# A change to a kernel

A Trainium2 kernel in raw Bass. Each change is traced through the code before it is run; then its result is given, and at the end why.

## The inputs

From the reference program:

~~~python
D_MODEL = 1024
BATCH = 1
SEQ = 256
DEPTH = 2
NORM_EPS = 1e-6
D_FF = 256 * ((8 * D_MODEL // 3 + 255) // 256)
CHUNK = 64
MIX_W = D_MODEL
M_DH = 64
M_W = MIX_W // 4
M_HEADS = M_W // M_DH
R_DH = 64
R_W = MIX_W // 4
R_HEADS = R_W // R_DH
ROPE_BASE = 10000.0
G_DH = 128
G_W = MIX_W - M_W - R_W
G_HEADS = G_W // G_DH
CONV_K = 4
IN_SIZES = (M_W, M_W, M_W, M_W, M_HEADS, M_HEADS,
            R_W, R_W, R_W, R_W,
            G_W, G_W, G_W, G_W, G_HEADS, G_HEADS)
IN_W = sum(IN_SIZES)
D_MIX = D_MODEL
GLA_HEADS = 4
GLA_WIDTH = D_MIX // 2
GLA_DV = GLA_WIDTH // GLA_HEADS
GLA_DK = GLA_DV // 2
GLA_GATE_RANK = 16
GLA_GATE_NORMALIZER = 16.0
SGU_WIDTH = D_MIX - GLA_WIDTH
SGU_GROUPS = 4
SGU_GROUP_DIM = SGU_WIDTH // SGU_GROUPS
SGU_WINDOW = 128
COL_Q = GLA_HEADS * GLA_DK
COL_K = GLA_HEADS * GLA_DK
COL_V = GLA_WIDTH
COL_R = GLA_WIDTH
COL_A = GLA_GATE_RANK
COL_SU = SGU_WIDTH
COL_SV = SGU_WIDTH
PEER_HEADS = 8
PEER_NKEYS = 128
PEER_TOPK = 16
PEER_DQ = 256
def setup_inputs(seed=0):
    out = dict(first_inputs(seed))
    for name, value in second_inputs(seed + 1).items():
        if name != "x":
            out[name + "_2"] = value
    return out
def setup_inputs(seed=0):
    import zlib
    import numpy as np
    out = dict(_drawn_inputs(seed))
    spreads = {}
    factors = {'m_i_bias': 64.0,
     'm_out_norm': 4.452,
     'r_out_norm': 4.469,
     'g_out_norm': 3.413,
     'ffn2_norm': 3.595,
     'b_gate_2': 4.482,
     'gla_norm_g_2': 7.229,
     'sgu_ln_g_2': 7.656,
     'sgu_ln_b_2': 18.335,
     'sgu_b_2': 17.37}
    for name, (base, spread) in spreads.items():
        noise = np.random.default_rng([zlib.crc32(name.encode()), seed]).standard_normal(out[name].shape)
        drawn = base * np.exp(spread * noise) if base else spread * noise
        out[name] = __import__('jax').numpy.asarray(drawn.astype(out[name].dtype))
    for name, factor in factors.items():
        out[name] = (out[name] * factor).astype(out[name].dtype)
    return out
~~~

## The kernel

This version passes the check below. Parts that the changes do not touch are left out, as marked.

~~~python
from contextlib import ExitStack
import numpy as np
import concourse.bass as bass
from concourse import mybir
F32 = mybir.dt.float32
U32 = mybir.dt.uint32
F32R = mybir.dt.float32r
F16 = mybir.dt.float16
ALU = mybir.AluOpType
ACT = mybir.ActivationFunctionType
AX_X = mybir.AxisListType.X
P = 128
D = 1024
T = 256
NB = T // P
DC = D // P
DEPTH = 2
D_FF = 2816
FT = D_FF // P
# ... lines 20 to 26 left out
EPS1 = 1e-6
# ... lines 28 to 38 left out
GATE_SCALE = 2.0 ** 15
GROUPS = P // 4
ROUND = 16 * TOPK
C_ID, C_TRI, C_ONE, C_IOTA = 0, 128, 256, 384
# ... lines 43 to 46 left out
P_ALOG = P_BIAS + 12
P_W16 = P_ALOG + 4
# ... lines 49 to 78 left out
    for part, stages in parts:
# ... lines 80 to 86 left out
def build_program(nc, x, stream, consts, consts1, levels, p1, p2, swt, wa, wgu, rows1, rows2, rows3, out):
    ctx = ExitStack()
    with ctx:
        def sem(name):
            return ctx.enter_context(nc.semaphore(name))
# ... lines 92 to 129 left out
        st = at("st", place, [P, 32])
# ... lines 131 to 134 left out
        w16 = at("w16", place + 224, [P, 2, 128], F32R)
# ... lines 136 to 139 left out
        ACC = [ctx.enter_context(nc.psum_tensor(f"acc{i}", [P, 512], F32)) for i in range(4)]
        ident = cst[:, C_ID:C_ID + 128]
# ... lines 142 to 155 left out
        xs = area(NB, D)
        y = area(NB, D)
        sil = area(2, T)
        prod = area(2, T)
        masks = area(LEVELS, P)
        def lvl(n):
# ... lines 162 to 167 stand in the diff
        mqk = area(4, T)
        cin = area(12, T + 4)
        cT = area(12, T)
        tok = area(NB, 1792)
# ... lines 172 to 260 left out
        job_done = sem("job_done")
# ... lines 262 to 264 left out
        first_in = sem("first_in")
        const_in = sem("const_in")
        x_in = [sem(f"x_in{b}") for b in range(NB)]
# ... lines 268 to 297 left out
        xsp_high = sem("xsp_high")
# ... lines 299 to 301 left out
        def ev(name):
            if name not in named:
                named[name] = sem(name)
            return named[name]
# ... lines 306 to 309 left out
        class Group:
            def __init__(self, part, name):
                self.k, self.j, self.u = BASE[part, name]
            def bank(self, q):
                return W[(self.k + q) % 4]
            def claim(self, pe, q, it=0):
                n = (self.k + q) // 4
                if n > 0:
                    pe.wait_ge(bank_free[(self.k + q) % 4], n + it)
            def ready(self, eng, q):
                eng.wait_ge(job_done, self.j + q + 1)
            def ready_unit(self, eng, i, it=0):
                eng.wait_ge(unit_done, self.u + i + 1 + it)
            def free(self, ins, q):
                ins.then_inc(bank_free[(self.k + q) % 4], 1)
            def freed(self, eng, q, it=0):
                eng.wait_ge(bank_free[(self.k + q) % 4], (self.k + q) // 4 + 1 + it)
            def unit(self, pe, i, it=0):
                n = self.u + i
                pe.wait_ge(low_done, n + 1 + it)
                return wsp[:, n % SPLIT, :, :]
        class Pairs(Group):
            def bank(self, c):
                return W[(self.k + c // 2) % 4][:, T * (c % 2):T * (c % 2) + T]
            def both(self, c):
                return W[(self.k + c // 2) % 4][:, :]
            def free(self, ins, c, n=1):
                ins.then_inc(bank_free[(self.k + c // 2) % 4], n)
            def freed(self, eng, c):
                eng.wait_ge(bank_free[(self.k + c // 2) % 4], (self.k + c // 2) // 4 + 1 + c % 2)
        def spills(slot):
            return len([j for j in range(U_FIRST, NKEYS) if j % 4 == slot])
        class Chain:
            def __init__(self, eng, semaphore):
                self.eng, self.sem, self.n = eng, semaphore, 0
            def __call__(self, ins):
                ins.then_inc(self.sem, 1)
                self.n += 1
                self.eng.wait_ge(self.sem, self.n)
        class Splitter:
            def __init__(self, eng, high):
                self.eng, self.high, self.next = eng, high, 0
            def one(self, n, it=0, body=6):
                src, dst = ring[:, n % RING, :], wsp[:, n % SPLIT, :, :]
                if self.high:
                    self.eng.wait_ge(slot_loaded[n % RING], 16 * (n // RING + 1) + (16 * body // RING) * it)
                    if n >= SPLIT:
                        self.eng.wait_ge(unit_done, n - SPLIT + 1 + body * it)
                    self.eng.activation(dst[:, 0, :], src, ACT.Copy).then_inc(high_done, 1)
                else:
                    self.eng.wait_ge(high_done, n + 1 + body * it)
                    self.eng.tensor_tensor(dst[:, 1, :], src, dst[:, 0, :].bitcast(F32), ALU.subtract)\
                        .then_inc(low_done, 1)
            def upto(self, n):
                while self.next <= min(n, UNITS - 1):
                    self.one(self.next)
                    self.next += 1
        TILES = 2 * DEPTH * FT
        acc_use = {}
        for l in range(DEPTH):
            for part in (f"ffn1{l}", f"mix1{l}", f"ffn2{l}"):
                acc_use[part] = len(acc_use)
        for l in range(DEPTH):
            for part in (f"mix2{l}", f"peer{l}s", f"peer{l}"):
                acc_use[part] = len(acc_use)
# ... lines 375 to 380 stand in the diff
        @block.sync
        def _(sp):
            sp.dma_start(h[:, 0, :], x[0:P, :]).then_inc(x_in[0], 16)
            sp.dma_start(h[:, 1, :], x[P:T, :]).then_inc(x_in[1], 16)
            sp.dma_start(cst[:, :], consts).then_inc(first_in, 16)
            sp.dma_start(pr1[:, :, :], p1.rearrange("l p n -> p l n")).then_inc(first_in, 16)
# ... lines 387 to 453 left out
                at_unit = V.u + ahead + NKEYS - 7
            loads(at_unit, UNITS)
            for b in range(NB):
                sp.wait_ge(ev("out_ready"), b + 1)
# ... lines 458 to 463 stand in the diff
                pool.wait_ge(ev("square_ready"), served[0])
                pool.tensor_tensor(a, a, mhalf.broadcast_to(a.shape), ALU.pow).then_inc(ev("rsqrt_ready"), 1)
        def pool_mix1(pool, step, part, l):
            serve(pool, st[:, 2:3])
            serve(pool, st[:, 3:4])
# ... lines 469 to 486 left out
        def _(pool):
# ... lines 488 to 490 left out
            step = Chain(pool, pool_step)
            step(pool.memset(back0, 0.0))
            pool.memset(eps1, EPS1)
            step(pool.memset(mhalf, -0.5))
# ... lines 495 to 500 stand in the diff
                    pool.dma_start(pr2[:, :, :], p2.rearrange("l p n -> p l n")).then_inc(const_in, 16)
                    pool.wait_ge(const_in, 48)
                    load_rows(rows2[0, 0], rows2[0, 1])
# ... lines 504 to 509 stand in the diff
            serve(pool, st[:, 3:4])
            serve(pool, moments[:, 0, 1:2])
            serve(pool, moments[:, 1, 1:2])
            for l in range(DEPTH):
# ... lines 514 to 543 left out
                with pool.Fori(0, POOL_LOWS // RING) as it:
                    for n in range(first, first + RING):
                        pool.wait_ge(high_done, n + 1 + RING * it)
                        dst = wsp[:, n % SPLIT, :, :]
                        pool.tensor_tensor(dst[:, 1, :], ring[:, n % RING, :], dst[:, 0, :].bitcast(F32), ALU.subtract)                            .then_inc(low_done, 1)
# ... lines 549 to 568 left out
        def _(pe):
# ... lines 570 to 594 left out
            def norm_xT(part, src, first, second, busy, between=None):
                G = Pairs(part, "xT")
                for q in range(4):
                    G.claim(pe, q)
                for _ in range(busy):
                    pe.matmul(G.both(6), lhsT=xsp[:, 0, 6, 0:128], rhs=xcs[:, 4, :, :].rearrange("p s t -> p (s t)"),
                              start=True, stop=True)
                for c in range(DC):
                    if c == 0:
                        pe.wait_ge(ev(first[0]), first[1])
                    elif c == DC // 2 and first[0] == "xs_ready":
                        pe.wait_ge(ev(first[0]), first[1] + 1)
                    pe.transpose(G.bank(c)[:, 0:128], src[:, 0, 128 * c:128 * c + 128], ident)
                if between is not None:
                    acc_claim(pe, between)
                    for _ in range(6):
                        pe.matmul(ACC[0][:, :], lhsT=xsp[:, 0, 6, 0:128],
                                  rhs=xcs[:, 4, :, :].rearrange("p s t -> p (s t)"), start=True, stop=True)
                for c in range(DC):
                    if c == 0:
                        pe.wait_ge(ev(second[0]), second[1])
                    elif c == DC // 2 and second[0] == "xs_ready":
                        pe.wait_ge(ev(second[0]), second[1] + 1)
# ... lines 618 to 623 stand in the diff
                for q in range(n):
                    c = first + q
                    G.claim(pe, q)
                    if q == 0:
                        pe.wait_ge(ev(count[0]), count[1])
                    for b in range(NB):
                        mm = pe.transpose(G.bank(q)[:, 128 * b:128 * b + 128], src[:, b, 128 * c:128 * c + 128], ident)
                    mm.then_inc(job_done, 1)
                return G
            def down_unit(G, i, act, first, last, it=0):
                w = G.unit(pe, i, it)
                for b in range(NB):
                    order = [(m, n) for n in range(2) for m in range(3)] if last else [(m, n) for m in range(3) for n in range(2)]
                    for m, n in order:
                        pa, pw = PARTS[m]
                        mm = pe.matmul(ACC[2 * b + n][:, :], lhsT=act[:, pa, 128 * b:128 * b + 128],
                                       rhs=w[:, pw, 512 * n:512 * n + 512],
                                       start=(first and m == 0), stop=(last and m == 2))
                        if last and m == 2 and n == 0:
                            mm.then_inc(ev("half_block"), 1)
# ... lines 644 to 651 stand in the diff
                    for m in range(2):
                        G.claim(pe, 2 * t + m, it)
                        wide_unit(G, i + m, G.bank(2 * t + m)[:, :], 6 * it, X if t == 0 and m == 0 else None)
                def down(t, first, last, it=0):
# ... lines 656 to 663 stand in the diff
                with pe.Fori(0, (FT - 4) // 2) as it:
                    for t in (3, 4):
                        gate_up(t, it)
                        down(t - 1, False, False, it)
                gate_up(FT - 1)
# ... lines 669 to 675 stand in the diff
                    for q in range(first, n):
                        G.claim(pe, q)
                        product_unit(G, q, G.bank(q)[:, 0:T])
                K = Group(part, "tok")
                def tokens(t):
                    g, i = t // 4, t % 4
                    if t == 0:
                        acc_claim(pe, part)
                    elif i == 0 and g >= 2:
# ... lines 685 to 696 left out
                pe.wait_ge(ev("w16_low"), l + 1)
# ... lines 698 to 702 left out
                mm.then_inc(job_done, 1)
# ... lines 704 to 710 left out
                mm.then_inc(job_done, 1)
# ... lines 712 to 720 left out
                pe.matmul(o[:, 20:24], lhsT=ones, rhs=cg[:, 1, 4:8], start=True, stop=True).then_inc(job_done, 1)
# ... lines 722 to 727 left out
                mm.then_inc(job_done, 1)
                def head_sums(name, sq_):
# ... lines 730 to 735 left out
                    mm.then_inc(job_done, 1)
# ... lines 737 to 739 left out
                def spread(name, src, first, n):
                    G = Group(part, name)
                    for q in range(2):
# ... lines 743 to 748 left out
                        mm.then_inc(job_done, 1)
# ... lines 750 to 757 left out
                mm.then_inc(job_done, 1)
# ... lines 759 to 763 left out
                mm.then_inc(job_done, 1)
                def pair_products(name, first):
                    G = Group(part, name)
                    for q in range(2):
# ... lines 768 to 774 left out
                        mm.then_inc(job_done, 1)
# ... lines 776 to 783 left out
                for half in range(2):
# ... lines 785 to 788 left out
                    mm.then_inc(job_done, 1)
# ... lines 790 to 792 left out
                def turn(n):
# ... lines 794 to 797 left out
                    for half in range(2):
# ... lines 799 to 808 left out
                        mm.then_inc(job_done, 1)
                def mul(n):
# ... lines 811 to 816 left out
                    for half in range(2):
# ... lines 818 to 823 left out
                        mm.then_inc(job_done, 1)
                def add(n):
# ... lines 826 to 830 left out
                    for pair in range(4):
                        for r in range(2):
# ... lines 833 to 840 left out
                            if pair == 3:
                                mm.then_inc(job_done, 1)
                def keys_values(n):
                    G = Group(part, f"gtr{n}")
                    for q in range(2):
# ... lines 846 to 851 left out
                        mm.then_inc(job_done, 1)
                def head_scores(name, qk, q0, k0, pair):
# ... lines 854 to 856 left out
                    for b in range(NB):
                        for i in (2 * pair, 2 * pair + 1):
# ... lines 859 to 862 left out
                            else:
                                pe.matmul(G.bank(i)[:, 256:384], lhsT=kh[:, 128:256], rhs=qh[:, 128:256],
                                          start=True, stop=True).then_inc(job_done, 1)
                def head_out(name, p, v, n, of):
                    G, scores = Group(part, name), Group(part, of)
                    for b in range(NB):
# ... lines 869 to 876 left out
                        mm.then_inc(job_done, 1)
# ... lines 878 to 911 left out
                for q in range(4):
# ... lines 913 to 917 left out
                    mm.then_inc(job_done, 1)
# ... lines 919 to 931 left out
                def heads(name, pairs):
# ... lines 933 to 938 left out
                    mm.then_inc(job_done, 1)
# ... lines 940 to 972 left out
            def mix2(part, l):
                X = norm_xT(part, h, ("ln_first", 2 * l + 1), ("ln_ready", 2 * l + 1), 20 if l else 41, part)
# ... lines 975 to 982 left out
                mm.then_inc(job_done, 1)
                S, G, QK4 = G, Group(part, "logg"), Group(part, "tt")
                for q in range(4):
                    QK4.claim(pe, q)
                    product_unit(QK4, q, QK4.bank(q)[:, 0:T])
                    if q == 0:
# ... lines 989 to 994 left out
                        mm.then_inc(job_done, 1)
# ... lines 996 to 1012 left out
                def diagonal():
# ... lines 1014 to 1018 left out
                    for m in range(2):
                        for b in range(NB):
                            for odd in range(2):
# ... lines 1022 to 1025 left out
                                if m and b:
                                    mm.then_inc(job_done, 1)
                def level_products(n):
# ... lines 1029 to 1032 left out
                    for m in range(2):
                        for b in range(NB if n < LEVELS else 1):
                            for odd in range(2):
# ... lines 1036 to 1043 left out
                                if m and (b or n == LEVELS):
                                    mm.then_inc(job_done, 1)
# ... lines 1046 to 1057 left out
                for b in range(NB):
# ... lines 1059 to 1065 left out
                    mm.then_inc(job_done, 1)
# ... lines 1067 to 1072 left out
                for b in range(NB):
# ... lines 1074 to 1077 left out
                    mm.then_inc(job_done, 1)
# ... lines 1079 to 1087 left out
            def peer(part, l):
                X = norm_xT(part, h, ("ln_first", 2 * l + 2), ("ln_ready", 2 * l + 2), 20, part + "s")
# ... lines 1090 to 1096 left out
                for b in range(NB):
                    for i in range(PH):
# ... lines 1099 to 1107 left out
                        if b and i % 2:
                            mm.then_inc(job_done, 1)
# ... lines 1110 to 1122 left out
                mm.then_inc(job_done, 1)
# ... lines 1124 to 1141 left out
                def value_unit(i, first, last, it=None):
                    n = 0 if it is None else it
                    pe.wait_ge(act_low, n * 6 + (TILES + NKEYS * l + i + 1))
                    down_unit(G, i, hsp[:, i % 2, :, :], first, last, 6 * n)
                value_unit(0, True, False)
                value_unit(1, False, False)
                with pe.Fori(0, 20) as it:
                    for q in range(6):
                        value_unit(2 + q, False, False, it)
                for q in range(122, 128):
# ... lines 1152 to 1160 stand in the diff
        @block.scalar
        def _(act):
            step = Chain(act, act_step)
            split = Splitter(act, True)
            def xsp_highs(part, name, gain, first=0, n=DC, dst=xsp):
                G = Group(part, name)
                for q in range(n):
                    c = first + q
                    G.ready(act, q)
                    act.activation(dst[:, 0, c, :], G.bank(q)[:, 0:T], ACT.Copy,
                                   scale=1.0 if gain is None else gain[:, c:c + 1]).then_inc(xsp_high, 1)
            def x_highs(part, gain):
                G = Pairs(part, "xT")
                for c in range(0, DC, 2):
                    G.ready(act, c + 1)
                    if gain is not None:
                        for d in (c, c + 1):
                            act.activation(xsp[:, 0, d, :], G.bank(d), ACT.Copy, scale=gain[:, d:d + 1]).then_inc(xsp_high, 1)
                    else:
                        act.activation(xsp[:, 0, c:c + 2, :], G.both(c).rearrange("p (c t) -> p c t", c=2), ACT.Copy)\
                           .then_inc(xsp_high, 2)
            def head_squares(G, q, d, waste, sums):
                for b in range(NB):
                    G.ready(act, q + b)
                    for i in range(4):
                        c = slice(d * i, d * i + d)
# ... lines 1187 to 1206 stand in the diff
                    act.wait_ge(ev("mean_ready"), NB * normed[0] + b + 1)
                    act.activation(xs[:, b, :], h[:, b, :], ACT.Square, bias=moments[:, b, 0:1], accum_out=st[:, b:b + 1])\
# ... lines 1209 to 1223 stand in the diff
                def high(t, it=0):
                    act.wait_ge(prod_done, tiles + t + 1 + 2 * it)
                    if t >= 2:
# ... lines 1227 to 1233 stand in the diff
                with act.Fori(0, (FT - 4) // 2) as it:
                    for t in (3, 4):
                        split.one(G.u + 3 * t, it)
                        split.one(G.u + 3 * t + 1, it)
                        gate(t, it)
                        split.one(G.u + 3 * t + 2, it)
                        high(t, it)
                split.next = G.u + 3 * (FT - 1)
                split.upto(G.u + 3 * FT - 2)
                gate(FT - 1)
                split.upto(G.u + 3 * FT - 1)
                high(FT - 1)
                split.upto(G.u + 3 * FT + 1)
            def mix1(part, l):
                squares(f"ffn1{l}")
                act.wait_ge(const_in, 48)
                act.activation(w16[:, 0, :], pr1[:, l, P_W16:P_W16 + 128], ACT.Copy).then_inc(ev("w16_high"), 1)
                x_highs(part, pr1[:, l, P_MIX:P_MIX + 8])
                def channel(name, q, tile):
# ... lines 1253 to 1257 left out
                    G.free(act.activation(cT[:, tile, :], src, ACT.Copy,
                                          scale=pr1[:, l, P_CONV + 4 * tile + 3:P_CONV + 4 * tile + 4]), q)
# ... lines 1260 to 1266 left out
                for q in range(4):
                    channel("ttk", q, 4 + q)
                    if q == 0:
# ... lines 1270 to 1273 left out
                        act.activation(bet, g16[:, :, 12:16], ACT.Exp, scale=-1.0).then_inc(ev("beta_exp"), 1)
                        act.activation(lsg[:, 2], lsg[:, 1], ACT.Ln, bias=1.0).then_inc(ev("gate_ln"), 1)
                for q in range(4):
                    channel("ttv", q, 8 + q)
                    if q == 1:
                        silu(1, 4)
                        act.wait_ge(ev("conv_silu"), 3 * l + 1)
                        act.activation(gsqk, cT[:, 4:8, :], ACT.Square).then_inc(ev("gsqk_ready"), 1)
# ... lines 1282 to 1302 left out
                act.activation(guard, guard, ACT.Exp, scale=-1.0).then_inc(ev("guard_ready"), 1)
                for n in range(2):
# ... lines 1305 to 1309 left out
                    if n == 0:
# ... lines 1311 to 1313 left out
                        act.activation(gsqq, cT[:, 0:4, :], ACT.Square).then_inc(ev("gsqq_ready"), 1)
# ... lines 1315 to 1350 left out
                def keys_values(n):
# ... lines 1352 to 1355 left out
                    for q in range(2):
# ... lines 1357 to 1359 left out
                        for b in range(NB):
                            act.activation(kbe[:, i, b, :], G.bank(q)[:, 128 * b:128 * b + 128], ACT.Copy,
                                           scale=kfac[:, b, i:i + 1])
                            ins = act.activation(vb[:, i, b, :], G.bank(q)[:, 256 + 128 * b:384 + 128 * b], ACT.Copy,
                                                 scale=bet[:, b, i:i + 1])
# ... lines 1365 to 1415 left out
                def out_squares(b):
                    G = Group(part, f"out{b}")
                    G.ready(act, 0)
                    for i in range(4):
                        c = slice(128 * i, 128 * i + 128)
                        ins = act.activation((hh, sq)[b][:, c], G.bank(0)[:, c], ACT.Square, scale=qn[:, b, i:i + 1],
                                             accum_out=ssq[:, b, i:i + 1])
# ... lines 1423 to 1432 left out
            def mix2(part, l):
                act.wait_ge(ev("wa_in"), 16 * (l + 1))
                act.activation(w16[:, 0, :], wa_sb.rearrange("p c n -> p (c n)"), ACT.Copy).then_inc(ev("wa_high"), 1)
# ... lines 1436 to 1440 left out
                for q in range(4):
                    split.upto(G.u + q + 2)
                    G.ready_unit(act, q)
                    G.free(act.activation(qkT[:, (q + 2) % 4, :], G.bank(q)[:, 0:T], ACT.Copy,
                                          scale=0.125 if q < 2 else 1.0), q)
# ... lines 1446 to 1451 left out
                def decays(m):
# ... lines 1453 to 1455 left out
                    act.activation(lv_e[:, m % 2], dff[:, m % 2], ACT.Exp, scale=1.0 / 16.0).then_inc(ev("lv_exp"), 1)
                def taken(g):
                    func, at = ((ACT.Copy, 0), (ACT.Silu, 512), (ACT.Gelu, 1536), (ACT.Gelu, 1024))[g]
                    K.ready_unit(act, 4 * g + 3)
                    for b in range(NB):
                        act.activation(tok2[:, b, at:at + 512], ACC[2 * (g % 2) + b][:, :], func).then_inc(tok_taken, 1)
# ... lines 1462 to 1481 left out
            def peer(part, l):
# ... lines 1483 to 1524 left out
                for q in range(U_FIRST, NKEYS):
# ... lines 1526 to 1534 left out
                    for g in range(groups_behind(q - 1), groups_behind(q)):
# ... lines 1536 to 1538 left out
                        act.activation(gates[:, :, 4 * g:4 * g + 4],
                                       ACC[g % 4][:, :].rearrange("p (t j) -> p j t", t=4), ACT.Copy,
                                       scale=1.0 / GATE_SCALE).then_inc(g_moved, 1)
# ... lines 1542 to 1564 left out
        def _(dve):
            step = Chain(dve, dve_step)
            ts, tt, stt = dve.tensor_scalar, dve.tensor_tensor, dve.scalar_tensor_tensor
            split = Splitter(dve, False)
            lows = [0]
            def xsp_lows(part, name, gain, first=0, n=DC, dst=xsp):
                G = Group(part, name)
                for q in range(n):
                    c = first + q
                    lows[0] += 1
                    dve.wait_ge(xsp_high, lows[0])
                    G.free(stt(dst[:, 1, c, :], G.bank(q)[:, 0:T], 1.0 if gain is None else gain[:, c:c + 1],
                               dst[:, 0, c, :].bitcast(F32), ALU.mult, ALU.subtract), q)
# ... lines 1578 to 1587 stand in the diff
                        G.free(tt(xsp[:, 1, c:c + 2, :], G.both(c).rearrange("p (c t) -> p c t", c=2),
                                  xsp[:, 0, c:c + 2, :].bitcast(F32), ALU.subtract), c, 2)
            norms = [0]
            root = [0]
            asked = [0]
            def rsqrt(ins):
# ... lines 1594 to 1604 stand in the diff
                dve.wait_ge(ev("rsqrt_ready"), asked[0])
            def rms(part, gain):
                rms_scale()
                for b in range(NB):
                    scaled()
# ... lines 1610 to 1624 stand in the diff
                G, i = last
                if b == 0:
                    blocks[0] += 1
                for n in range(2):
                    if n == 0:
                        dve.wait_ge(ev("half_block"), NB * (blocks[0] - 1) + b + 1)
                    elif b == 0:
                        dve.wait_ge(ev("first_block"), blocks[0])
                    else:
                        G.ready_unit(dve, i)
                    hs = h[:, b, 512 * n:512 * n + 512]
                    if sums:
                        ins = stt(hs, hs, scale_h, ACC[2 * b + n][:, :], ALU.mult, ALU.add,
                                  accum_out=st[:, 4 + 2 * b + n:5 + 2 * b + n])
                    else:
                        ins = stt(hs, ACC[2 * b + n][:, :], scale_acc, hs, ALU.mult, ALU.add)
# ... lines 1641 to 1659 stand in the diff
                    G.free(dve.tensor_reduce(usum, o[:, :].rearrange("p (s t) -> p t s", s=2), AX_X, ALU.add), 2 * t + 1)
                    G.freed(dve, 2 * t + 1, it)
                    dve.wait_ge(silu_done, tiles + t + 1 + 2 * it)
                    if tiles + t >= 2:
                        dve.wait_ge(act_low, tiles + t - 1 + 2 * it)
                    tt(prod[:, t % 2, :], usum, sil[:, t % 2, :], ALU.mult).then_inc(prod_done, 1)
                def low(t, it=0):
                    dve.wait_ge(prod_done, tiles + t + 1 + 2 * it)
                    dve.wait_ge(act_high, tiles + t + 1 + 2 * it)
                    tt(hsp[:, t % 2, 1, :], prod[:, t % 2, :], hsp[:, t % 2, 0, :].bitcast(F32), ALU.subtract)\
                        .then_inc(act_low, 1)
# ... lines 1671 to 1676 stand in the diff
                with dve.Fori(0, (FT - 4) // 2) as it:
                    for t in (3, 4):
# ... lines 1679 to 1695 stand in the diff
                    summed[0] += 1
                    dve.wait_ge(ev("head_sums"), summed[0])
                    ts(ss[:, b, :], ss[:, b, :], 1.0 / d, eps, ALU.mult, ALU.add).then_inc(ev("square_ready"), 1)
                for b in range(NB):
# ... lines 1700 to 1702 left out
                    dve.wait_ge(ev("rsqrt_ready"), asked[0])
# ... lines 1704 to 1707 left out
            def mix1(part, l):
# ... lines 1709 to 1747 left out
                tt(el, gl, cs[:, :, 4:8], ALU.subtract).then_inc(ev("gcols_ready"), 1)
# ... lines 1749 to 1759 left out
                def rsqrt_sums(name, dst, scale):
# ... lines 1761 to 1764 left out
                    ts(dst, dst, scale, scale * EPS1, ALU.mult, ALU.add).then_inc(ev("square_ready"), 1)
# ... lines 1766 to 1768 left out
                dve.wait_ge(ev("rsqrt_ready"), asked[0])
# ... lines 1770 to 1849 left out
                def subtract(n):
# ... lines 1851 to 1934 left out
                ts(ssm, ssm, 1.0 / 64, EPS1, ALU.mult, ALU.add).then_inc(ev("square_ready"), 1)
# ... lines 1936 to 1940 left out
                dve.wait_ge(ev("rsqrt_ready"), asked[0])
# ... lines 1942 to 1953 left out
                for b in range(NB):
                    summed[0] += 1
                    dve.wait_ge(ev("head_sums"), summed[0])
                    ts(ssq[:, b, :], ssq[:, b, :], 1.0 / 128, EPS1, ALU.mult, ALU.add).then_inc(ev("square_ready"), 1)
                for b in range(NB):
                    G = Group(part, f"out{b}")
                    asked[0] += 1
                    dve.wait_ge(ev("rsqrt_ready"), asked[0])
# ... lines 1962 to 1964 left out
                    G.free(tt(w, o, ssq[:, b, :].unsqueeze(2).broadcast_to([P, 4, 128]), ALU.mult), 0)
                    G.freed(dve, 0)
                    ins = tt(y_, w, g, ALU.mult)
                ins.then_inc(ev("y_ready"), 1)
# ... lines 1969 to 1975 stand in the diff
                for b in range(NB):
                    if part is None:
                        scaled()
                        ins = stt(h[:, b, :], h[:, b, :], st[:, 2 + b:3 + b], final_row, ALU.mult, ALU.mult,
                                  accum_out=st[:, 4 + 2 * b:5 + 2 * b])
                        step(ins)
                        ins = ts(moments[:, b, 0:1], st[:, 4 + 2 * b:5 + 2 * b], -1.0 / D, None, ALU.mult)
                    else:
                        add_block(b, last, 1.0, ALPHA, True)
                        if b == 0:
                            dve.wait_ge(ev("h_first"), blocks[0])
                        else:
                            h_added(dve, part)
# ... lines 1989 to 1991 left out
                if part is None:
                    dve.memset(st[:, 31:32], 0.0).then_inc(side_free, 1)
# ... lines 1994 to 2001 left out
                for b in range(NB):
# ... lines 2003 to 2007 left out
                    dve.wait_ge(ev("rsqrt_ready"), asked[0])
# ... lines 2009 to 2016 left out
                dve.memset(st[:, 31:32], 0.0).then_inc(rows_free, 1)
                dve.memset(st[:, 30:31], 0.0).then_inc(ev("ln_ready"), 1)
            def mix2(part, l):
# ... lines 2020 to 2080 left out
                dve.tensor_copy(st[:, 29:30], ident[:, 0:1]).then_inc(ev("at_ready"), 1)
# ... lines 2082 to 2098 left out
                ts(bag[:, :, 1:2], bag[:, :, 1:2], EPS2, None, ALU.add).then_inc(ev("square_ready"), 1)
# ... lines 2100 to 2104 left out
                dve.wait_ge(ev("rsqrt_ready"), asked[0])
# ... lines 2106 to 2108 left out
                dve.memset(st[:, 31:32], 0.0).then_inc(rows_free, 1)
# ... lines 2110 to 2125 left out
                dve.memset(st[:, 30:31], 0.0).then_inc(ev("y_ready"), 1)
# ... lines 2127 to 2138 left out
            def peer(part, l):
# ... lines 2140 to 2219 left out
                dve.memset(st[:, 31:32], 0.0).then_inc(acc_free, 1)
# ... lines 2221 to 2295 left out
                def low(j, it=0):
                    dve.wait_ge(act_high, it * 12 + (TILES + NKEYS * l + j + 1))
                    tt(hsp[:, j % 2, 1, :], arena[:, bass.ds(it * (12 * T) + j * T, T)],
                       hsp[:, j % 2, 0, :].bitcast(F32), ALU.subtract).then_inc(act_low, 1)
# ... lines 2300 to 2374 left out
def lay_out(v):
    units = np.empty((UNITS, P, 1024), np.float32)
    first = {n: u for n, (_, _, u) in BASE.items()}
    def put(part, name, a, i=0, step=1):
        u = first[part, name] + i
        units[u:u + step * (len(a) - 1) + 1:step] = a
    def ffn(part, gate, up, down):
        g, u, d = columns(gate), columns(up), down.reshape(FT, P, 1024)
        put(part, "ffn", g[:1], 0)
        put(part, "ffn", u[:1], 1)
        put(part, "ffn", g[1:], 2, 3)
        put(part, "ffn", u[1:], 3, 3)
        put(part, "ffn", d[:-1], 4, 3)
        put(part, "ffn", d[-1:], 3 * FT - 1)
# ... lines 2389 to 2452 left out
~~~

## The check

Each version is built for the chip and then run in the instruction-level simulator with its race detector on. The run must end, and the outputs must be finite and agree with the reference within bounds. A version can fail by a data race, a semaphore race, a deadlock, NaN or inf, wrong values, a read of memory that it has not written, or a refusal by the build. The simulator fills memory that was never written with NaN and refuses most reads of bytes that still belong to an earlier tile.

## Change 1, to the kernel above

~~~diff
--- before.py
+++ after.py
@@ -162,6 +162,7 @@
             return masks[:, n, :]
         gsum = xs[:, 0, 0:2 * T].rearrange("p (a t) -> p a t", a=2)
         usum = xs[:, 0, 2 * T:3 * T]
+        root_row = xs[:, 1, 0:T]
         mark = used[0]
         cst1 = area(C_N1)
         pr1 = area(DEPTH, P_N)
@@ -375,6 +376,15 @@
         def acc_claim(pe, part):
             if acc_use[part]:
                 pe.wait_ge(acc_free, acc_use[part])
+        def h_quarter(eng, before, b, n):
+            if before is None:
+                eng.wait_ge(x_in[b], 16)
+            elif n == 0:
+                eng.wait_ge(ev("h_half"), NB * acc_use[before] + b + 1)
+            elif b == 0:
+                eng.wait_ge(ev("h_first"), acc_use[before] + 1)
+            else:
+                h_added(eng, before)
         def h_added(eng, part):
             eng.wait_ge(acc_free, acc_use[part] + 1)
         block = ctx.enter_context(nc.Block())
@@ -458,6 +468,7 @@
                 sp.dma_start(out[P * b:P * b + P, :], h[:, b, :]).then_inc(stored, 16)
             sp.wait_ge(stored, 16 * NB)
         served = [0]
+        roots_at = {}
         def serve(pool, a, times=1):
             for _ in range(times):
                 served[0] += 1
@@ -495,6 +506,7 @@
             for l in range(DEPTH):
                 serve(pool, st[:, 2:3])
                 serve(pool, st[:, 3:4])
+                roots_at[f"ffn1{l}"] = served[0]
                 if l == 0:
                     pool.dma_start(masks, levels[LEVELS:2 * LEVELS].rearrange("n p t -> p n t")).then_inc(const_in, 16)
                     pool.dma_start(cst1, consts1).then_inc(const_in, 16)
@@ -504,6 +516,7 @@
                 pool_mix1(pool, step, f"mix1{l}", l)
                 serve(pool, st[:, 2:3])
                 serve(pool, st[:, 3:4])
+                roots_at[f"ffn2{l}"] = served[0]
             h_added(pool, f"mix1{DEPTH - 1}")
             pool.dma_start(final_row, rows1.partition_broadcast(P)).then_inc(side_in, 16)
             serve(pool, st[:, 2:3])
@@ -618,6 +631,18 @@
                     pe.transpose(G.bank(c)[:, 128:256], src[:, 1, 128 * c:128 * c + 128], ident)\
                       .then_inc(job_done, 1)
                 return G
+            def raw_xT(part, before):
+                G = Pairs(part, "xT")
+                for q in range(4):
+                    G.claim(pe, q)
+                for b in range(NB):
+                    for c in range(DC):
+                        if c % (DC // 2) == 0:
+                            h_quarter(pe, before, b, c // (DC // 2))
+                        mm = pe.transpose(G.bank(c)[:, 128 * b:128 * b + 128], h[:, b, 128 * c:128 * c + 128], ident)
+                        if b:
+                            mm.then_inc(job_done, 1)
+                return G
             def make_xT(part, src, name, count, first=0, n=DC, busy=0):
                 G = Group(part, name)
                 busy_bank(G, 3, busy)
@@ -644,8 +669,8 @@
                     if last and b == 0:
                         mm.then_inc(ev("first_block"), 1)
                 mm.then_inc(unit_done, 1)
-            def ffn(part, n, tiles):
-                X = norm_xT(part, xs, ("xs_ready", 4 * n - 3), ("xs_ready", 4 * n - 1), 9 if n > 1 else 0)
+            def ffn(part, n, before, tiles):
+                X = raw_xT(part, before)
                 G = Group(part, "ffn")
                 def gate_up(t, it=0):
                     i = 3 * t - 1 if t else 0
@@ -656,8 +681,14 @@
                     pe.wait_ge(act_low, tiles + t + 1 + 2 * it)
                     down_unit(G, min(3 * t + 4, 3 * FT - 1), hsp[:, t % 2, :, :], first, last, 6 * it)
                 gate_up(0)
+                acc_claim(pe, part)
+                pe.wait_ge(ev("rsqrt_ready"), roots_at[part])
+                for b in range(NB):
+                    mm = pe.matmul(ACC[0][:, 128 * b:128 * b + 128], lhsT=st[:, 2 + b:3 + b].to_broadcast([P, P]), rhs=ident,
+                                   start=True, stop=True)
+                mm.then_inc(ev("roots_spread"), 1)
                 gate_up(1)
-                acc_claim(pe, part)
+                pe.wait_ge(ev("root_row_ready"), n)
                 down(0, True, False)
                 gate_up(2)
                 down(1, False, False)
@@ -669,7 +700,7 @@
                 down(FT - 2, False, False)
                 down(FT - 1, False, True)
             def mix1(part, l):
-                X = norm_xT(part, xs, ("xs_ready", 12 * l + 5), ("xs_ready", 12 * l + 7), 9)
+                X = norm_xT(part, xs, ("xs_ready", 4 * l + 1), ("xs_ready", 4 * l + 3), 9)
                 pe.wait_ge(const_in, 48)
                 def channels(name, n, first=0):
                     G = Group(part, name)
@@ -1152,9 +1183,9 @@
                     value_unit(q, False, q == 127)
             pe.wait_ge(first_in, 32)
             for l in range(DEPTH):
-                ffn(f"ffn1{l}", 3 * l + 1, 2 * l * FT)
+                ffn(f"ffn1{l}", 2 * l + 1, f"ffn2{l - 1}" if l else None, 2 * l * FT)
                 mix1(f"mix1{l}", l)
-                ffn(f"ffn2{l}", 3 * l + 3, (2 * l + 1) * FT)
+                ffn(f"ffn2{l}", 2 * l + 2, f"mix1{l}", (2 * l + 1) * FT)
             for l in range(DEPTH):
                 mix2(f"mix2{l}", l)
                 peer(f"peer{l}", l)
@@ -1187,20 +1218,15 @@
                         ins = act.activation(waste[b][:, c], G.bank(q + b)[:, c], ACT.Square,
                                              accum_out=sums[:, b, i:i + 1])
                     ins.then_inc(ev("head_sums"), 1)
-            def squares(before=None):
+            def square(before, b, n, scale):
+                h_quarter(act, before, b, n)
+                s = slice(512 * n, 512 * n + 512)
+                act.activation(xs[:, b, s], h[:, b, s], ACT.Square, scale=scale,
+                               accum_out=st[:, 8 + 2 * b + n:9 + 2 * b + n]).then_inc(ev("sumsq_half"), 1)
+            def squares(before):
                 for b in range(NB):
                     for n in range(2):
-                        if before is None:
-                            act.wait_ge(x_in[b], 16)
-                        elif n == 0:
-                            act.wait_ge(ev("h_half"), NB * acc_use[before] + b + 1)
-                        elif b == 0:
-                            act.wait_ge(ev("h_first"), acc_use[before] + 1)
-                        else:
-                            h_added(act, before)
-                        s = slice(512 * n, 512 * n + 512)
-                        act.activation(xs[:, b, s], h[:, b, s], ACT.Square, scale=1.0 / 32,
-                                       accum_out=st[:, 8 + 2 * b + n:9 + 2 * b + n]).then_inc(ev("sumsq_half"), 1)
+                        square(before, b, n, 1.0 / 32)
             normed = [0]
             def ln_squares():
                 for b in range(NB):
@@ -1209,15 +1235,17 @@
                        .then_inc(ev("sumsq"), 1)
                 normed[0] += 1
             def ffn(part, l, gain, before, tiles):
-                squares(before)
+                for b, n in ((0, 0), (0, 1), (1, 0)):
+                    square(before, b, n, 1.0 / 16)
                 split.upto(Group(part, "ffn").u)
                 if before is None:
                     split.upto(1)
                     act.wait_ge(first_in, 32)
                 x_highs(part, pr1[:, l, gain:gain + 8])
+                square(before, 1, 1, 1.0 / 16)
                 G = Group(part, "ffn")
                 def gate(t, it=0):
-                    G.freed(act, 2 * t, it)
+                    act.wait_ge(ev("gate_scaled"), tiles + t + 1 + 2 * it)
                     if tiles + t >= 2:
                         act.wait_ge(prod_done, tiles + t - 1 + 2 * it)
                     act.activation(sil[:, t % 2, :], gsum[:, t % 2, :], ACT.Silu).then_inc(silu_done, 1)
@@ -1227,7 +1255,10 @@
                         G.ready_unit(act, 3 * (t - 2) + 4, 6 * it)
                     act.activation(hsp[:, t % 2, 0, :], prod[:, t % 2, :], ACT.Copy).then_inc(act_high, 1)
                 for t in range(3):
-                    split.upto(G.u + (3 * t + 1 if t else 2))
+                    split.upto(G.u + (3 * t + 1 if t else 3))
+                    if t == 0:
+                        act.wait_ge(ev("roots_spread"), tiles // FT + 1)
+                        act.activation(root_row, ACC[0][:, 0:T], ACT.Copy, scale=2.0).then_inc(ev("root_row_ready"), 1)
                     gate(t)
                     split.upto(G.u + (3 * t + 2 if t else 3))
                     high(t)
@@ -1578,10 +1609,13 @@
             def x_lows(part, gain):
                 G = Pairs(part, "xT")
                 for c in range(0, DC, 2):
-                    lows[0] += 2
-                    dve.wait_ge(xsp_high, lows[0])
+                    if gain is None:
+                        lows[0] += 2
+                        dve.wait_ge(xsp_high, lows[0])
                     if gain is not None:
                         for d in (c, c + 1):
+                            lows[0] += 1
+                            dve.wait_ge(xsp_high, lows[0])
                             G.free(stt(xsp[:, 1, d, :], G.bank(d), gain[:, d:d + 1], xsp[:, 0, d, :].bitcast(F32),
                                        ALU.mult, ALU.subtract), d)
                     else:
@@ -1594,11 +1628,11 @@
                 ins.then_inc(ev("square_ready"), 1)
                 asked[0] += 1
                 dve.wait_ge(ev("rsqrt_ready"), asked[0])
-            def rms_scale():
+            def rms_scale(eps=EPS1):
                 for b in range(NB):
                     root[0] += 1
                     dve.wait_ge(ev("sumsq_half"), 2 * root[0])
-                    ts(st[:, 2 + b:3 + b], st[:, 8 + 2 * b:9 + 2 * b], st[:, 9 + 2 * b:10 + 2 * b], EPS1, ALU.add, ALU.add)\
+                    ts(st[:, 2 + b:3 + b], st[:, 8 + 2 * b:9 + 2 * b], st[:, 9 + 2 * b:10 + 2 * b], eps, ALU.add, ALU.add)\
                         .then_inc(ev("square_ready"), 1)
             def scaled():
                 asked[0] += 1
@@ -1610,15 +1644,12 @@
                     for n in range(2):
                         s = slice(512 * n, 512 * n + 512)
                         ts(xs[:, b, s], h[:, b, s], st[:, 2 + b:3 + b], None, ALU.mult).then_inc(ev("xs_ready"), 1)
-                if part[0:3] == "mix":
-                    l = int(part[-1])
-                    dve.wait_ge(const_in, 48)
-                    dve.wait_ge(ev("w16_high"), l + 1)
-                    tt(w16[:, 1, :], pr1[:, l, P_W16:P_W16 + 128], w16[:, 0, :].bitcast(F32), ALU.subtract)\
-                        .then_inc(ev("w16_low"), 1)
-                split.upto(Group(part, "ttk" if part[0:3] == "mix" else "ffn").u + 1)
-                if part == "ffn10":
-                    dve.wait_ge(first_in, 32)
+                l = int(part[-1])
+                dve.wait_ge(const_in, 48)
+                dve.wait_ge(ev("w16_high"), l + 1)
+                tt(w16[:, 1, :], pr1[:, l, P_W16:P_W16 + 128], w16[:, 0, :].bitcast(F32), ALU.subtract)\
+                    .then_inc(ev("w16_low"), 1)
+                split.upto(Group(part, "ttk").u + 1)
                 x_lows(part, gain)
             blocks = [0]
             def add_block(b, last, scale_acc, scale_h, sums=False):
@@ -1641,19 +1672,22 @@
                         if n == 0:
                             ins.then_inc(ev("h_half"), 1)
                 ins.then_inc(acc_free if b else ev("h_first"), 1)
-            def add_to_h(part, last, scale_acc, scale_h):
-                add_block(0, last, scale_acc, scale_h)
-                add_block(1, last, scale_acc, scale_h)
-                h_added(dve, part)
             def ffn(part, l, gain, tiles):
-                rms(part, pr1[:, l, gain:gain + 8])
                 G = Group(part, "ffn")
+                split.upto(G.u + 1)
+                if part == "ffn10":
+                    dve.wait_ge(first_in, 32)
+                x_lows(part, pr1[:, l, gain:gain + 8])
+                rms_scale(4.0 * EPS1)
                 def gate_sum(t, it=0):
                     G.ready_unit(dve, 3 * t - 1 if t else 0, 6 * it)
                     if tiles + t >= 2:
                         dve.wait_ge(silu_done, tiles + t - 1 + 2 * it)
                     o = G.bank(2 * t)
                     G.free(dve.tensor_reduce(gsum[:, t % 2, :], o[:, :].rearrange("p (s t) -> p t s", s=2), AX_X, ALU.add), 2 * t)
+                def gate_scale(t, it=0):
+                    G.freed(dve, 2 * t, it)
+                    tt(gsum[:, t % 2, :], gsum[:, t % 2, :], root_row, ALU.mult).then_inc(ev("gate_scaled"), 1)
                 def up(t, it=0):
                     G.ready_unit(dve, 3 * t if t else 1, 6 * it)
                     o = G.bank(2 * t + 1)
@@ -1671,6 +1705,12 @@
                 for t in range(3):
                     split.upto(G.u + (3 * t + 1 if t else 2))
                     gate_sum(t)
+                    if t == 0:
+                        split.upto(G.u + 3)
+                        for b in range(NB):
+                            scaled()
+                        dve.wait_ge(ev("root_row_ready"), tiles // FT + 1)
+                    gate_scale(t)
                     split.upto(G.u + (3 * t + 2 if t else 3))
                     up(t)
                     low(t)
@@ -1679,17 +1719,21 @@
                         for n in range(2):
                             split.one(G.u + 3 * t + n, it)
                         gate_sum(t, it)
+                        gate_scale(t, it)
                         split.one(G.u + 3 * t + 2, it)
                         up(t, it)
                         low(t, it)
                 split.next = G.u + 3 * (FT - 1)
                 split.upto(G.u + 3 * FT - 2)
                 gate_sum(FT - 1)
+                gate_scale(FT - 1)
                 split.upto(G.u + 3 * FT - 1)
                 up(FT - 1)
                 low(FT - 1)
                 split.upto(G.u + 3 * FT)
-                add_to_h(part, (G, 3 * FT - 1), 0.5, 1.0)
+                add_block(0, (G, 3 * FT - 1), st[:, 2:3], 1.0)
+                add_block(1, (G, 3 * FT - 1), st[:, 3:4], 1.0)
+                h_added(dve, part)
             summed = [0]
             def head_norms(G, q, d, eps, dst, gate, buf, ss):
                 for b in range(NB):
@@ -1969,7 +2013,9 @@
                 split.upto(Group(part, "wout0").u + 4)
                 xsp_lows(part, "yT1", pr1[:, l, P_Y:P_Y + 8], 4, 4)
                 split.upto(Group(part, "wout1").u + 4)
-                add_to_h(part, (Group(part, "wout1"), 3), 1.0, 1.0)
+                add_block(0, (Group(part, "wout1"), 3), 1.0, 1.0)
+                add_block(1, (Group(part, "wout1"), 3), 1.0, 1.0)
+                h_added(dve, part)
             normed = [0]
             def layer_norm(n, part=None, last=None):
                 normed[0] += 1
~~~

### Trace

1. Inventory in diff order.
 - `root_row = xs[:, 1, 0:T]`, a new SBUF alias.
 - `h_quarter`: waits on x_in, h_half, h_first, acc_free.
 - `roots_at`: host-side counts of rsqrt_ready.
 - PE `raw_xT`: transposes of h into four W banks, job_done. PE `ffn`: acc_claim moved, two broadcast matmuls into ACC[0], roots_spread, root_row_ready. mix1 xs_ready thresholds renumbered.
 - ACT: `square` with a scale of 1/16 in ffn, the last quarter after x_highs, gate waits on gate_scaled, a copy into root_row.
 - DVE: `x_lows` waits per tile, `rms_scale(eps)`, ffn without rms, `gate_scale`, add_block with pointer scales, add_to_h inlined.

2. Is the algebra unchanged? With scale 1/16 the halves sum to 4·mean(x²), since 1024/256 = 4, and eps is 4·EPS1. The pow of -0.5 gives r/2. root_row uses `scale=2.0`, hence r, and gate is silu(r·g). The up factor lacks r, and add_block multiplies by st[:, 2:3] = r/2, which replaces 0.5 and restores it. Gain stays on the contraction partitions. Values agree.

3. Does the broadcast matmul build the row? lhsT[k,m] = st[k] and rhs = identity give out[m,n] = st[n], with n spanning 128b to 128b+127 for token block b. The row is correct in every partition. The second `start=True` clears bits but not data, and nothing accumulates there. ACC[0] is claimed first; ACT reads after roots_spread; PE waits root_row_ready before down(0) overwrites ACC[0]. That access closes.

4. Counts. roots_at is filled while the pool function is built, before the PE function, after st[:,2:3] and st[:,3:4] were served. root_row_ready on PE waits n = 1,2,3,4; DVE waits tiles//FT+1, with tiles 0,22,44,66, also 1,2,3,4. gate_scaled for tile 0 waits 1; for t=3, it=0 it waits 4; for t=4, it=8, 21; for t=21, 22. Matched by one increment per gate_scale. mix1 alone now raises xs_ready, four per layer: l=0 uses 1 to 4, l=1 uses 5 to 8, as renumbered.

5. Does raw_xT read h too early? For ffn10 each block waits its own x_in at 16, and PE already waited first_in 32 for ident. For ffn20, before = mix10 with acc_use 1: h_half 3, h_first 2, h_half 4, acc_free 2. These follow DVE's writes quarter by quarter. For ffn11, before = ffn20 with acc_use 2: 5, 3, 6, 3. The reads are ordered.

6. Can the shared xs bytes clash? Squares write all of xs; gsum occupies xs[:,0,0:512], usum the next 256, root_row xs[:,1,0:256]. DVE's rms_scale waits sumsq_half 2 then 4 in the first ffn, so all squares precede the first gate_sum. ACT's copy into root_row follows roots_spread, which follows those squares through rsqrt_ready. The next part's first square waits h_half, after DVE's last gate_scale. Ordered.

7. Is there a wait cycle at t=0? PE does gate_up(0), then needs rsqrt_ready. DVE reaches rms_scale after x_lows; ACT runs the last square after x_highs; both need only raw_xT. ACT and DVE split through u+3 before waiting on the row, so gate_up(1) on units 2 and 3 is fed. SPLIT's value is in left-out lines; unit_done for gate_up(0) does not depend on the row. No cycle shows. The removed `G.freed(act, 2*t)` is covered since gate_scale waits freed on DVE before gate_scaled rises.

8. Which banks does the finer `x_lows` touch? `Pairs.bank(c)` is `W[(self.k + c // 2) % 4][:, T*(c%2):...]`. Take c=0: d=0 uses columns 0-255 and d=1 columns 256-511 of the same [P,512] F32 tensor, one 2 KiB bank. ACT waits ready for c+1=1, then issues two activations back to back, each adding one to xsp_high. Before the change, DVE did `lows[0] += 2` and waited for both, so ACT had left the bank. Now `lows[0] += 1; dve.wait_ge(xsp_high, lows[0])` passes at 1, right after the first activation, while ACT has the d=1 read of that bank next with no wait between.

9. Could something order ACT's d=1 read against DVE's d=0 read? ACT's loop holds no wait within the pair, and DVE's wait names only the first increment. The columns are disjoint, but the Trainium skill's PSUM page says ScalarE and VectorE reads of one bank and 32-partition quadrant collide even on disjoint columns, reads against reads included; the hardware does not arbitrate. All 128 partitions are used, so every quadrant overlaps. The middle pair c=4,5 (wait 5, ACT reading d=5) and the last c=6,7 repeat it. DVE's d=1 read waits for the second high, but ACT then moves to the next bank, so only the first read of each pair is exposed.

10. Is mix1 affected too? It calls x_highs and x_lows with a gain, so the same overlap appears there. The gain-None branch keeps its wait for two and moves both halves in one instruction, so it stays separated.

11. Remaining operands: st pointer scalars in add_block are [P,1] F32 from SBUF with one PSUM tensor input, which is legal. gate_scale has both inputs in SBUF from partition 0. DVE called `scaled()` twice before the row arrived, so add_block's read of st follows Pool's write.

12. Weighing: arithmetic, counts and SBUF ordering hold. The exposed fault is the unordered ACT and DVE pair on one W bank, in the first ffn and on every pair after. It would be met early, if the detector treats reads by two engines as a bank conflict. The forecast is a bank conflict, with doubt left only about how strictly read against read is judged.

Verdict before the run: it fails with a data race (chance of passing: 38 in 100).

### Result

The version failed with a data race.

~~~text
PsumBankConflict: PSUM bank conflict (core 0): DVE READ(work0) and the earlier Activation READ(work0) both use PSUM bank 0, partitions 0-31, and nothing orders them: the earlier instruction is Activation instruction #7 and engine DVE is only synchronized with Activation instructions through #6.
Prior Instruction I-13271 : ACT Activation out=[dt.float32r@xsp_54_set+512:[[4096, 128], [1, 256]]] in=[dt.float32@work0_set+256:[[512, 128], [1, 256]], 0, dt.float32@scratch_51_set+7169:[[32768, 128], [1, 1]], 0] func=ActivationFunctionType.Copy  update:S[xsp_high]++1
Current Instruction I-17052 : DVE TensorScalarPtr wait:S[xsp_high]>=1 out=[dt.float32r@xsp_54_set+256:[[4096, 128], [1, 256]]] in=[dt.float32@work0_set:[[512, 128], [1, 256]], dt.float32@scratch_51_set+7168:[[32768, 128], [1, 1]], dt.float32@xsp_54_set:[[4096, 128], [1, 256]]] op0=AluOpType.mult reverse0=False op1=AluOpType.subtract reverse1=False apply_transpose=False is_tensor_scalar_addr=False is_scalar_tensor_tensor=True is_tensor_tensor_scan=False negate_second_output=False  update:S[bank_free0]++1
~~~

## Trying a fix

Steps 8 and 9 found it: Activation #7 is the d=1 read at work0_set+256, I-17052 is DVE's d=0 read, released by xsp_high>=1 and so synchronized only through #6. DVE must again wait for both increments of a pair; this also mends mix1's pairs.

~~~diff
--- before.py
+++ after.py
@@ -1610,11 +1610,8 @@
                 G = Pairs(part, "xT")
                 for c in range(0, DC, 2):
-                    if gain is None:
-                        lows[0] += 2
-                        dve.wait_ge(xsp_high, lows[0])
+                    lows[0] += 2
+                    dve.wait_ge(xsp_high, lows[0])
                     if gain is not None:
                         for d in (c, c + 1):
-                            lows[0] += 1
-                            dve.wait_ge(xsp_high, lows[0])
                             G.free(stt(xsp[:, 1, d, :], G.bank(d), gain[:, d:d + 1], xsp[:, 0, d, :].bitcast(F32),
                                        ALU.mult, ALU.subtract), d)
~~~

The wait for two covers both ACT reads of a bank before DVE's first read, and ACT's next pair lies in another bank. The total of xsp_high stays at eight per x_highs, and ACT needs nothing from DVE within a pair, so no cycle arises. What remains is a second fault hidden behind this early one: the row through ACC[0], the xs aliases, or SPLIT in a left-out line. Their waits appear closed. Chance of passing: 83 in 100.

The patched version passed the check.

The run confirms that one wait per pair in `x_lows` orders both ACT reads of a bank before DVE's first read there, and that no second fault hid behind this one in the simulator; the patched version was not run on a chip. The patch cures the fault. It gives up the finer waits, and with them DVE's start on the d=0 half before ACT's d=1 read. The forecast's mention of SPLIT rested on a left-out line.

## Why change 1 failed

The rule that decides is in the message and in the PSUM page of the Trainium skill: ScalarE and VectorE collide on one bank and 32-partition quadrant, reads against reads included, even at disjoint columns. Before the change, one wait for both increments of a pair protected these lines. On a chip, reads that overlap would by that page raise `PSUM_COLLISION` and mostly return wrong data; that is not run.

The trace in hindsight. The forecast before the run was right. Steps 8 and 9 decided it. The recounts hold: waits of 1, 5 and 7 at c=0, 4 and 6 in the first ffn, to which 3 at c=2 belongs as well, and `gate_scaled` at 4, 21 and 22. Step 12's doubt about how strictly reads are judged is settled by the message. Step 10's extension to mix1 follows from the shared functions, though the message names only the c=0 pair. Step 7 left SPLIT to left-out lines; the pass of the patched version, which differs only in `x_lows`, leaves no deadlock there in the simulator. Step 7's "both need only raw_xT" is too short: `x_lows` also waits for ACT's `xsp_high`, and DVE's `split.upto(G.u + 1)` before it waits for ACT's `high_done`; the same pass shows that neither closes a cycle. Step 12's "every pair after" is too wide, since pairs moved without a gain are separated, as step 10 says.

To carry over. When a wait for two increments is split into one wait each, check whether the producer's second instruction accesses the same PSUM bank and quadrant as the consumer's first, because accesses by two engines that nothing orders can collide there, reads against reads included, even at disjoint columns.
